# Earlier input loads, looser issue ordering at phase starts, and reshuffled projection, PSUM and query-weight preparation in a fused MLA + RWKV-7 layer

A Trainium2 kernel in Tile, reviewed for correctness before it was run.

## The reference

~~~python
import jax, jax.numpy as jnp
from jax import lax
import numpy as np
D_MODEL = 1024
BATCH = 1
SEQ = 1024
DEPTH = 1
D_MIX = D_MODEL
MLA_HEADS = 4
MLA_NOPE = 128
MLA_ROPE = 64
MLA_V = 128
MLA_WIDTH = MLA_HEADS * MLA_V
Q_LORA = 256
KV_LORA = 128
ROPE_THETA = 10000.0
Q_BLOCK = 128
RW_HEAD = 64
RW_WIDTH = D_MIX - MLA_WIDTH
RW_HEADS = RW_WIDTH // RW_HEAD
W_LORA = 64
A_LORA = 64
RW_GN_EPS = 64e-5
NORM_EPS = 1e-6
MLA_COLS = Q_LORA + KV_LORA + MLA_ROPE
RW_SHIFT_COLS = 3 * RW_WIDTH + W_LORA + A_LORA
GATE_COLS = D_MIX
D_IN = MLA_COLS + RW_SHIFT_COLS + GATE_COLS
kernel_name = 'hymba_mla_rwkv7_sandwich'
def rmsnorm(x, g):
    xf = x.astype(jnp.float32)
    y = xf * lax.rsqrt(jnp.mean(xf * xf, axis=-1, keepdims=True) + NORM_EPS)
    return (y * g.astype(jnp.float32)).astype(x.dtype)
def rope_tables(positions):
    inv_freq = ROPE_THETA ** (-jnp.arange(0, MLA_ROPE, 2, dtype=jnp.float32) / MLA_ROPE)
    ang = positions.astype(jnp.float32)[..., None] * inv_freq
    ang = jnp.concatenate([ang, ang], axis=-1)
    return jnp.cos(ang), jnp.sin(ang)
def apply_rope(x, cos, sin):
    x1, x2 = jnp.split(x, 2, axis=-1)
    rot = jnp.concatenate([-x2, x1], axis=-1)
    return (x.astype(jnp.float32) * cos + rot.astype(jnp.float32) * sin).astype(x.dtype)
def token_shift(p):
    return jnp.pad(p[:, :-1], ((0, 0), (1, 0), (0, 0)))
def mla_attention(q_nope, q_rope, k_nope, k_rope, v):
    T = q_nope.shape[1]
    scale = (MLA_NOPE + MLA_ROPE) ** -0.5
    outs = []
    for i in range(T // Q_BLOCK):
        s, e = i * Q_BLOCK, (i + 1) * Q_BLOCK
        scores = (jnp.einsum('bqhd,bkhd->bhqk', q_nope[:, s:e], k_nope[:, :e])
                  + jnp.einsum('bqhr,bkr->bhqk', q_rope[:, s:e], k_rope[:, :e])).astype(jnp.float32) * scale
        mask = (s + jnp.arange(Q_BLOCK))[:, None] >= jnp.arange(e)[None, :]
        scores = jnp.where(mask, scores, -jnp.inf)
        probs = jax.nn.softmax(scores, axis=-1).astype(v.dtype)
        outs.append(jnp.einsum('bhqk,bkhd->bqhd', probs, v[:, :e]))
    return jnp.concatenate(outs, axis=1)
def wkv7_scan(r, w, k, v, kk, a):
    B, T, H, N = r.shape
    def step(S, inp):
        r_t, w_t, k_t, v_t, kk_t, a_t = inp
        sa = jnp.einsum('bhvk,bhk->bhv', S, -kk_t)
        S = (S * w_t[:, :, None, :] + sa[..., None] * (kk_t * a_t)[:, :, None, :]
             + v_t[..., None] * k_t[:, :, None, :])
        return S, jnp.einsum('bhvk,bhk->bhv', S, r_t)
    xs = tuple(jnp.moveaxis(t.astype(jnp.float32), 1, 0) for t in (r, w, k, v, kk, a))
    S0 = jnp.zeros((B, H, N, N), jnp.float32)
    _, ys = lax.scan(step, S0, xs)
    return jnp.moveaxis(ys, 0, 1)
def setup_inputs(seed: int = 0) -> dict:
    key = jax.random.key(seed)
    ks = jax.random.split(key, 24)
    L = DEPTH
    f32 = jnp.float32
    def nrm(k, shape, scale):
        return jax.random.normal(k, shape, f32) * scale
    x = nrm(ks[0], (BATCH, SEQ, D_MODEL), 1.0)
    offset = jax.random.randint(ks[1], (BATCH, 1), 0, 4096, dtype=jnp.int32)
    positions = offset + jnp.arange(SEQ, dtype=jnp.int32)[None, :]
    return {
        'x': x,
        'positions': positions,
        'norm_pre_g': 1.0 + nrm(ks[2], (L, D_MODEL), 0.02),
        'w_in': nrm(ks[3], (L, D_MODEL, D_IN), D_MODEL ** -0.5),
        'mla_q_norm_g': 1.0 + nrm(ks[4], (L, Q_LORA), 0.02),
        'mla_w_uq': nrm(ks[5], (L, Q_LORA, MLA_HEADS * (MLA_NOPE + MLA_ROPE)), Q_LORA ** -0.5),
        'mla_kv_norm_g': 1.0 + nrm(ks[6], (L, KV_LORA), 0.02),
        'mla_w_ukv': nrm(ks[7], (L, KV_LORA, MLA_HEADS * (MLA_NOPE + MLA_V)), KV_LORA ** -0.5),
        'rw_mu': jax.random.uniform(ks[8], (L, RW_SHIFT_COLS), f32),
        'rw_w0': -2.5 + nrm(ks[9], (L, RW_WIDTH), 0.5),
        'rw_w2': nrm(ks[10], (L, W_LORA, RW_WIDTH), 0.5 * W_LORA ** -0.5),
        'rw_a0': nrm(ks[11], (L, RW_WIDTH), 0.1),
        'rw_a2': nrm(ks[12], (L, A_LORA, RW_WIDTH), 0.5 * A_LORA ** -0.5),
        'rw_k_k': 0.85 + nrm(ks[13], (L, RW_WIDTH), 0.05),
        'rw_k_a': 1.0 + nrm(ks[14], (L, RW_WIDTH), 0.05),
        'rw_r_k': nrm(ks[15], (L, RW_HEADS, RW_HEAD), 0.1),
        'rw_ln_g': 1.0 + nrm(ks[16], (L, RW_WIDTH), 0.02),
        'rw_ln_b': nrm(ks[17], (L, RW_WIDTH), 0.02),
        'w_out': nrm(ks[18], (L, D_MIX, D_MODEL), D_MIX ** -0.5),
        'norm_post_g': 1.0 + nrm(ks[19], (L, D_MODEL), 0.02),
    }
def reference(x, positions, norm_pre_g, w_in, mla_q_norm_g, mla_w_uq, mla_kv_norm_g, mla_w_ukv,
              rw_mu, rw_w0, rw_w2, rw_a0, rw_a2, rw_k_k, rw_k_a, rw_r_k, rw_ln_g, rw_ln_b,
              w_out, norm_post_g):
    B, T, _ = x.shape
    f32 = jnp.float32
    cos, sin = rope_tables(positions)
    h = x
    for l in range(DEPTH):
        u = rmsnorm(h, norm_pre_g[l])
        p = u @ w_in[l]
        p_mla, p_rw, z = jnp.split(p, [MLA_COLS, MLA_COLS + RW_SHIFT_COLS], axis=-1)
        c_q, c_kv, k_r = jnp.split(p_mla, [Q_LORA, Q_LORA + KV_LORA], axis=-1)
        q = (rmsnorm(c_q, mla_q_norm_g[l]) @ mla_w_uq[l]).reshape(B, T, MLA_HEADS, MLA_NOPE + MLA_ROPE)
        q_nope, q_rope = jnp.split(q, [MLA_NOPE], axis=-1)
        kv = (rmsnorm(c_kv, mla_kv_norm_g[l]) @ mla_w_ukv[l]).reshape(B, T, MLA_HEADS, MLA_NOPE + MLA_V)
        k_nope, v_mla = jnp.split(kv, [MLA_NOPE], axis=-1)
        q_rope = apply_rope(q_rope, cos[:, :, None, :], sin[:, :, None, :])
        k_r = apply_rope(k_r, cos, sin)
        y_mla = mla_attention(q_nope, q_rope, k_nope, k_r, v_mla).reshape(B, T, MLA_WIDTH)
        ps = p_rw + (token_shift(p_rw) - p_rw) * rw_mu[l]
        r, k, v, xw, xa = jnp.split(
            ps, [RW_WIDTH, 2 * RW_WIDTH, 3 * RW_WIDTH, 3 * RW_WIDTH + W_LORA], axis=-1)
        w_log = -jax.nn.softplus(-(rw_w0[l] + jnp.tanh(xw) @ rw_w2[l]).astype(f32)) - 0.5
        decay = jnp.exp(-jnp.exp(w_log))
        a = jax.nn.sigmoid((rw_a0[l] + xa @ rw_a2[l]).astype(f32))
        kk = (k * rw_k_k[l]).astype(f32).reshape(B, T, RW_HEADS, RW_HEAD)
        kk = kk / jnp.maximum(jnp.linalg.norm(kk, axis=-1, keepdims=True), 1e-12)
        k = k.astype(f32) * (1.0 + (a - 1.0) * rw_k_a[l].astype(f32))
        heads = lambda t: t.reshape(B, T, RW_HEADS, RW_HEAD)
        r_h, k_h, v_h = heads(r.astype(f32)), heads(k), heads(v.astype(f32))
        y = wkv7_scan(r_h, heads(decay), k_h, v_h, kk, heads(a))
        mean = jnp.mean(y, axis=-1, keepdims=True)
        var = jnp.mean(jnp.square(y - mean), axis=-1, keepdims=True)
        y = ((y - mean) * lax.rsqrt(var + RW_GN_EPS)).reshape(B, T, RW_WIDTH)
        y = y * rw_ln_g[l].astype(f32) + rw_ln_b[l].astype(f32)
        bonus = jnp.sum(r_h * k_h * rw_r_k[l].astype(f32), axis=-1, keepdims=True) * v_h
        y_rw = (y + bonus.reshape(B, T, RW_WIDTH)).astype(x.dtype)
        y_cat = jnp.concatenate([y_mla, y_rw], axis=-1) * jax.nn.silu(z)
        out = y_cat @ w_out[l]
        h = h + rmsnorm(out, norm_post_g[l])
    return h
_first_inputs = setup_inputs
def setup_inputs(seed=0):
    import zlib
    import numpy as np
    out = dict(_first_inputs(seed))
    spreads = {}
    factors = {'mla_q_norm_g': 8.0,
     'mla_kv_norm_g': 8.0,
     'rw_k_k': 3.5,
     'rw_ln_g': 4.163,
     'rw_ln_b': 4.303,
     'norm_post_g': 3.995}
    for name, (base, spread) in spreads.items():
        noise = np.random.default_rng([zlib.crc32(name.encode()), seed]).standard_normal(out[name].shape)
        drawn = base * np.exp(spread * noise) if base else spread * noise
        out[name] = __import__('jax').numpy.asarray(drawn.astype(out[name].dtype))
    for name, factor in factors.items():
        out[name] = (out[name] * factor).astype(out[name].dtype)
    return out
_narrow_inputs = setup_inputs
def setup_inputs(seed=0):
    out = dict(_narrow_inputs(seed))
    wider = {'rw_w2': 3.23, 'rw_k_k': 5.88, 'rw_ln_g': 6.87, 'rw_ln_b': 6.98, 'norm_post_g': 3.28}
    for name, times in wider.items():
        mean = out[name].mean()
        out[name] = (mean + times * (out[name] - mean)).astype(out[name].dtype)
    return out
_drawn_inputs = setup_inputs
def setup_inputs(seed=0):
    import zlib
    import numpy as np
    out = dict(_drawn_inputs(seed))
    spreads = {}
    factors = {}
    for name, (base, spread) in spreads.items():
        noise = np.random.default_rng([zlib.crc32(name.encode()), seed]).standard_normal(out[name].shape)
        drawn = base * np.exp(spread * noise) if base else spread * noise
        out[name] = __import__('jax').numpy.asarray(drawn.astype(out[name].dtype))
    for name, factor in factors.items():
        out[name] = (out[name] * factor).astype(out[name].dtype)
    return out
~~~

## The kernel before

This version passed the check below.

Parts that the change does not touch are left out, as marked.

~~~python
import contextlib
import math
import concourse.bass as bass
import concourse.tile as tile
from concourse import mybir
F32 = mybir.dt.float32
F32R = mybir.dt.float32r
BF16 = mybir.dt.bfloat16
I32 = mybir.dt.int32
AF = mybir.ActivationFunctionType
ALU = mybir.AluOpType
AX = mybir.AxisListType
PSUM = bass.MemoryType.PSUM
DRAM = bass.MemoryType.DRAM
T = 1024
D = 1024
HALF = 512
CH = 64
NCH = HALF // CH
CO_R, CO_K, CO_V, CO_X, CO_Z = 448, 960, 1472, 1984, 2112
EPS = 1e-6
GN_EPS = 64e-5
LAM = math.exp(-0.5)
SCALE = 192 ** -0.5
V_MU_R, V_MU_K, V_MU_V, V_MU_X = 0, 4, 8, 12
V_W0, V_A0, V_KK, V_KA, V_RK, V_LG, V_LB = 13, 17, 21, 25, 29, 33, 37
V_PRE, V_QG, V_KVG = 41, 49, 51
NV = 52
C_ID, C_MA, C_CA, C_BO, C_CE, C_IF = 0, 128, 256, 384, 512, 640
NC_ = 672
TWO_PI_PARTS = (6.28125, 0.001934051513671875, 1.2552365660667419e-06, 1.5893254712295857e-08)
def hymba_layer(tc, *args):
    with tc.block(name="layer", schedule_with_timeline_sim=True):
        layer(tc, *args)
def layer(tc, x, pos, w_in, w_out, w_uq, w_ukv, vecs, w2, a2, consts, post_g, out):
    nc = tc.nc
    V, S, G, PE, SP = nc.vector, nc.scalar, nc.gpsimd, nc.tensor, nc.sync
    uid = [0]
    def alloc(pool, shape, tag, dt=F32, bufs=None):
        uid[0] += 1
        kw = {} if bufs is None else {"bufs": bufs}
        return pool.tile(list(shape), dt, tag=tag, name=f"{tag}_{uid[0]}", **kw)
    def rstd(ss, scale):
# ... lines 44 to 46 left out
        return ap.to_broadcast(list(shape))
    with tc.tile_pool(name="sb", bufs=1) as cp, \
            tc.tile_pool(name="psum", bufs=2, space=PSUM) as PP, \
            tc.tile_pool(name="dr", bufs=1, space=DRAM) as dp:
        def pj(shape=(128, 512)):
            return alloc(PP, shape, "pj", bufs=4)
        def wk(shape=(128, 512)):
            return alloc(PP, shape, "wk", bufs=2)
        def chp(shape=(128, 512)):
            return alloc(PP, shape, "ch", bufs=2)
        cst = alloc(cp, (128, NC_), "cst")
        vec = alloc(cp, (128, NV), "vec")
        SP.dma_start(cst, consts)
        SP.dma_start(vec, vecs)
        ident = cst[:, C_ID:C_ID + 128]
        maskA = cst[:, C_MA:C_MA + 128]
        causal = cst[:, C_CA:C_CA + 128]
        bones = cst[:, C_BO:C_BO + 128]
        center = cst[:, C_CE:C_CE + 128]
        invf = cst[:, C_IF:C_IF + 32]
        epst = alloc(cp, (128, 2), "epst")
        V.memset(epst[:, 0:1], EPS)
        V.memset(epst[:, 1:2], GN_EPS)
        scmask = alloc(cp, (128, NCH * 65), "scmask", BF16)
        G.memset(scmask, 1.0)
        G.memset(scmask[:, 0::65], 0.0)
        mhalf = alloc(cp, (128, 2), "mhalf")
        V.memset(mhalf, -0.5)
        omm = alloc(cp, (128, 13), "omm")
        V.tensor_scalar(omm, vec[:, 0:13], -1.0, 1.0, ALU.mult, ALU.add)
        oka = alloc(cp, (128, 4), "oka")
        V.tensor_scalar(oka, vec[:, V_KA:V_KA + 4], -0.5, 1.0, ALU.mult, ALU.add)
        hka = alloc(cp, (128, 4), "hka")
        V.tensor_scalar_mul(hka, vec[:, V_KA:V_KA + 4], 0.5)
        nkk = alloc(cp, (128, 4), "nkk")
        V.tensor_scalar_mul(nkk, vec[:, V_KK:V_KK + 4], -0.5)
        hwa = alloc(cp, (128, 8), "hwa")
        V.tensor_scalar_mul(hwa, vec[:, V_W0:V_W0 + 8], 0.5)
        hln = vec[:, V_LG:V_LG + 8]
        plast = alloc(cp, (128, 13), "plast")
        V.memset(plast, 0.0)
        id2 = alloc(cp, (128, 64), "id2")
        for r in (slice(0, 64), slice(64, 128)):
            G.tensor_copy(id2[r], ident[r, r])
        Sst = alloc(cp, (128, 4, 64), "Sst")
        V.memset(Sst, 0.0)
        zs = alloc(dp, (D, T), "zs")
# ... lines 94 to 97 left out
        E = locals()
        ops = recurrence(tc, E)
        ops.update(attention(tc, E))
        done = {}
        for op in " ".join(PROGRAM).split():
            name = op.rstrip("0123456789")
            with contextlib.ExitStack() as stack:
                for first in BEHIND.get(op, "").split():
                    for ins in done[first]:
                        stack.enter_context(tc.issue_after(ins.ins))
                done[op] = ops[name](*(int(i) for i in op[len(name):]))
PROGRAM = (
    "A0 X0 Z00 P00 E00 B Z01 P01 E01 Z02 P02 E02 P03 E03 I0 M0 Z03 Z04 Z05 Y06 A1 F0 C0 N00 G00 N01 G01 T0 X1",
    "P10 Z10 E10 Z11 P11 E11 Z12 P12 E12 P13 E13 I1 F1 C1 N10 G10 N11 G11 M1 Z13 T1 Z14 Z15 Z16 Z17 U K J Q0",
    "Q1 Q2 Q3 S",
)
BEHIND = {"X0": "A0", "F0": "A1", "Z11": "C0", "U": "F1", "S": "U", "B": "E00"}
def recurrence(tc, E):
    nc = tc.nc
    V, S, G, PE, SP = nc.vector, nc.scalar, nc.gpsimd, nc.tensor, nc.sync
    alloc, bc = E["alloc"], E["bc"]
    vec, omm, oka, hka, nkk, hwa, hln, plast, Sst = (
        E[k] for k in ("vec", "omm", "oka", "hka", "nkk", "hwa", "hln", "plast", "Sst"))
    ident, maskA, bones, center, scmask, id2 = (E[k] for k in ("ident", "maskA", "bones", "center", "scmask", "id2"))
    epst, x, w_in, w2, a2 = (E[k] for k in ("epst", "x", "w_in", "w2", "a2"))
    zs, yrw, cTd, krd, bvd = (E[k] for k in ("zs", "yrw", "cTd", "krd", "bvd"))
    P1, pj, wk, chp = E["cp"], E["pj"], E["wk"], E["chp"]
    def col(c):
        return vec[:, c:c + 1]
    ev = (slice(0, 64), slice(64, 128))
    le = [(l, e) for l in range(2) for e in range(2)]
    uH = alloc(P1, (128, 8, HALF), "uH", F32R)
    uL = alloc(P1, (128, 8, HALF), "uL", F32R)
    def stage_a(h):
        XT = (("v", "sq"), ("sg", "cs"), ("a", "k"), ("kf", "r"))
        for pr in range(2):
            xs = []
            for q in range(2):
                t = h * 4 + pr * 2 + q
                xh = [alloc(P1, (128, 512), XT[pr * 2 + q][i]) for i in range(2)]
                ss = alloc(P1, (128, 2), "ss1", bufs=4)
                for i in range(2):
                    SP.dma_start(xh[i], x[t * 128:(t + 1) * 128, i * 512:(i + 1) * 512])
                    junk = alloc(P1, (128, 512), "q", BF16)
                    S.activation(junk, xh[i], AF.Square, accum_out=ss[:, i:i + 1])
                G.tensor_tensor(ss[:, 0:1], ss[:, 0:1], ss[:, 1:2], ALU.add)
                norm = E["rstd"](ss[:, 0:1], 1.0 / D)
                for i in range(2):
                    if h:
                        S.activation(xh[i], xh[i], AF.Copy, scale=ss[:, 0:1])
                    else:
                        V.tensor_scalar(xh[i], xh[i], ss[:, 0:1], 1.0, ALU.mult, ALU.mult)
                xs.append(xh)
            for k2 in range(4):
                ps = pj((128, 2, 256))
                for kk in range(2):
                    kb = k2 * 2 + kk
                    for q in range(2):
                        turned = PE.transpose(ps[:, kk, q * 128:(q + 1) * 128], xs[q][kb // 4][:, (kb % 4) * 128:(kb % 4 + 1) * 128], ident)
                for kk in range(2):
                    kb = k2 * 2 + kk
                    sl = slice(pr * 256, pr * 256 + 256)
                    S.activation(uH[:, kb, sl], ps[:, kk], AF.Copy, scale=col(V_PRE + kb))
                    V.scalar_tensor_tensor(uL[:, kb, sl], ps[:, kk], col(V_PRE + kb),
                                           uH[:, kb, sl].bitcast(F32), ALU.mult, ALU.subtract)
        return norm, turned
    def load_w(src, shape):
        wf = alloc(P1, shape, "wf", bufs=3)
        SP.dma_start(wf, src)
        w_ = alloc(P1, (shape[0], 2) + shape[1:], "w", F32R, bufs=2)
        wh, wl = w_[:, 0], w_[:, 1]
        S.copy(wh, wf)
        n = shape[1]
        for i in range(0, n, max(1, n // 4)):
            sl = slice(i, i + max(1, n // 4))
            if shape[2] > 256:
                for j in range(0, shape[2], 224):
                    js = slice(j, j + 224)
                    G.tensor_tensor(wl[:, sl, js], wf[:, sl, js], wh[:, sl, js].bitcast(F32), ALU.subtract)
            else:
                G.tensor_tensor(wl[:, sl], wf[:, sl], wh[:, sl].bitcast(F32), ALU.subtract)
        return wh, wl
    def proj(c0):
        wh, wl = load_w(w_in[:, c0:c0 + 128].rearrange("(k p) n -> p k n", p=128), (128, 8, 128))
        ps = pj()
        n = 0
        for kb in range(8):
            for w_, u_ in ((wh, uH), (wh, uL), (wl, uH)):
                PE.matmul(ps, w_[:, kb], u_[:, kb], start=(n == 0), stop=(n == 23))
                n += 1
        return ps
    def shifted(ps, vi, tag, bufs):
        o = alloc(P1, (128, 512), tag, bufs=bufs)
        S.activation(o, ps, AF.Copy, scale=omm[:, vi:vi + 1])
        V.scalar_tensor_tensor(o[:, 1:512], ps[:, 0:511], col(vi), o[:, 1:512], ALU.mult, ALU.add)
        S.activation(o[:, 0:1], plast[:, vi:vi + 1], AF.Identity, bias=o[:, 0:1], scale=col(vi))
        S.copy(plast[:, vi:vi + 1], ps[:, 511:512])
        return o
    def lora_load():
        lorat = alloc(P1, (128, 4, 512), "lora", F32R)
        lora.update(w=(lorat[:, 0], lorat[:, 1]), a=(lorat[:, 2], lorat[:, 3]))
        for nm, src in (("w", w2), ("a", a2)):
            wf = alloc(P1, (128, 512), "wf", bufs=3)
            SP.dma_start(wf[0:64], src)
            SP.dma_start(wf[64:128], src)
            wh, wl = lora[nm]
            G.tensor_scalar(wh, wf, 1.0, 1.0, ALU.mult, ALU.mult)
            G.tensor_tensor(wl, wf, wh.bitcast(F32), ALU.subtract)
    def lora_in(h):
        px = shifted(proj(CO_X), V_MU_X, "v", 1)
        th = alloc(P1, (128, 512), "sq")
        S.activation(th[0:64], px[0:64], AF.Tanh)
        xw = alloc(P1, (128, 512), "xw", F32R)
        xa = alloc(P1, (128, 512), "xa", F32R)
        V.tensor_copy(xw[0:64], th[0:64])
        V.tensor_tensor(xw[64:128], th[0:64], xw[0:64].bitcast(F32), ALU.subtract)
        V.tensor_copy(xa[64:128], px[64:128])
        V.tensor_tensor(xa[0:64], px[64:128], xa[64:128].bitcast(F32), ALU.subtract)
        xx[h] = xw, xa
    def lora_mm(nm, xx, cb):
        wh, wl = lora[nm]
        ps = pj()
        PE.matmul(ps, wh[:, cb * 128:(cb + 1) * 128], xx, start=True, stop=False)
        PE.matmul(ps, wl[:, cb * 128:(cb + 1) * 128], xx, start=False, stop=True)
        return ps
    def half_tiles(h):
        AB = alloc(P1, (128, 2, 2, NCH, 128), "AB")
        gs = [dict(
            LS=alloc(P1, (128, 2, NCH, 2, 128), "LS", bufs=2),
            BK=alloc(P1, (128, 2, NCH, 2, 64), "BK", bufs=2),
            AB=AB[:, :, g],
            SV=alloc(P1, (128, NCH, 2, 2, 64), "SV", bufs=2),
        ) for g in range(2)]
        return dict(
            g=gs, AB=AB,
            Dg=alloc(P1, (128, 4, NCH), "Dg", bufs=2),
            sa=alloc(E["dp"], (2, 2, 2, 2, NCH, 32, 32), f"sa{h}"),
        )
    def prep(h, xx, cb, gt):
        LS, Dg = gt["g"][cb // 2]["LS"][:, cb % 2], gt["Dg"][:, cb]
        xw, xa = xx
        pw = lora_mm("w", xw, cb)
        sg = alloc(P1, (128, NCH, 65), "sg")
        G.memset(sg[:, :, 0:1], 0.0)
        S.activation(sg[:, :, 1:65], pw.rearrange("p (c t) -> p c t", t=64), AF.Tanh, bias=hwa[:, cb:cb + 1], scale=0.5)
        G.tensor_scalar(sg[:, :, 1:65], sg[:, :, 1:65], 0.5, 0.5, ALU.mult, ALU.add)
        pa = lora_mm("a", xa, cb)
        a = alloc(P1, (128, 512), "a")
        S.activation(a, pa, AF.Tanh, bias=hwa[:, 4 + cb:5 + cb], scale=0.5)
        cs = alloc(P1, (128, NCH, 65), "cs")
        V.tensor_tensor_scan(cs.rearrange("p c t -> p (c t)"), scmask, sg.rearrange("p c t -> p (c t)"),
                             0.0, ALU.mult, ALU.add)
        Ed = sg
        S.activation(Ed, cs, AF.Exp, scale=-LAM)
        Ei = cs[:, :, 1:65]
        S.activation(Ei, Ei, AF.Exp, scale=LAM)
        V.tensor_copy(Dg, Ed[:, :, 64])
        k = shifted(proj(CO_K + cb * 128), V_MU_K + cb, "k", 1)
        sq = alloc(P1, (128, 512), "sq")
        S.activation(sq, k, AF.Square, scale=col(V_KK + cb))
        kf = alloc(P1, (128, 512), "kf")
        G.tensor_scalar(kf, a, hka[:, cb:cb + 1], oka[:, cb:cb + 1], ALU.mult, ALU.add)
        V.tensor_tensor(kf, k, kf, ALU.mult)
        aE = a
        V.scalar_tensor_tensor(aE.rearrange("p (c t) -> p c t", t=64), a.rearrange("p (c t) -> p c t", t=64), 1.0, Ei,
                               ALU.add, ALU.mult)
        pl = alloc(P1, (128, NCH, 3, 64), "pl")
        k3 = k.rearrange("p (c t) -> p c t", t=64)
        V.scalar_tensor_tensor(pl[:, :, 1], k3, nkk[:, cb:cb + 1], aE.rearrange("p (c t) -> p c t", t=64),
                               ALU.mult, ALU.mult)
        kf3 = kf.rearrange("p (c t) -> p c t", t=64)
        V.tensor_tensor(pl[0:64, :, 2], kf3[0:64], Ei[0:64], ALU.mult)
        V.tensor_tensor(pl[64:128, :, 0], kf3[64:128], Ei[64:128], ALU.mult)
        for e in range(2):
            r = slice(e * 64, e * 64 + 64)
            V.scalar_tensor_tensor(LS[r, :, e, 0:64], k3[r], vec[r, V_KK + cb:V_KK + cb + 1], Ed[r, :, 0:64],
                                   ALU.mult, ALU.mult)
        rr = shifted(proj(CO_R + cb * 128), V_MU_R + cb, "r", 1)
        r3 = rr.rearrange("p (c t) -> p c t", t=64)
        for e in range(2):
            r = slice(e * 64, e * 64 + 64)
            V.tensor_tensor(LS[r, :, e, 64:128], r3[r], Ed[r, :, 1:65], ALU.mult)
        rk = alloc(P1, (128, 512), "q")
        V.scalar_tensor_tensor(rk, rr, col(V_RK + cb), kf, ALU.mult, ALU.mult)
        pss = wk((128, 4, 2))
        for w_ in range(4):
            PE.matmul(pss[:, w_], sq[:, w_ * 128:(w_ + 1) * 128], bones[:, 0::64], start=True, stop=True)
        rt = alloc(P1, (128, 4, 2), "rt", bufs=2)
        V.tensor_scalar_max(rt, pss, 1e-24)
        V.reciprocal(rt, rt)
        rn = alloc(P1, (128, NCH), "rn", bufs=2)
        for e in range(2):
            for i in range(2):
                S.copy(rn[e * 64:e * 64 + 64, i::2], rt[i * 64:i * 64 + 64, :, e])
        rs = alloc(P1, (128, NCH, 2), "rs", bufs=2)
        G.memset(rs, 1.0)
# ... lines 294 to 296 left out
        for c4 in range(0, NCH, 4):
# ... lines 298 to 300 left out
            mks.append(mk)
        v = shifted(proj(CO_V + cb * 128), V_MU_V + cb, "v", 1)
        return dict(rs=rs, mks=mks, rk=rk, v=v, pl=pl)
    def units(h, cb, gt, made):
        l = cb % 2
        LS, BK, AB = (gt["g"][cb // 2][k][:, l] for k in ("LS", "BK", "AB"))
        SV, Dg = gt["g"][cb // 2]["SV"][:, :, :, l], gt["Dg"][:, cb]
        rs, mks, rk, v, pl = (made[k] for k in ("rs", "mks", "rk", "v", "pl"))
        for c4 in range(0, NCH, 4):
            mk = mks[c4 // 4]
            pE = [wk((128, 4, 128)) for _ in range(2)]
            with tc.manual_schedule(engines={PE.engine}):
                for ci in range(4):
                    for e in range(2):
                        PE.matmul(pE[e][:, ci], pl[ev[e], c4 + ci, 1 - e:3 - e].rearrange("p a b -> p (a b)"),
                                  LS[ev[e], c4 + ci, e, :], start=True, stop=True)
            for e in range(2):
                r, o = slice(e * 64, e * 64 + 64), slice(64 - e * 64, 128 - e * 64)
                V.tensor_tensor(AB[r, c4:c4 + 4], pE[e][r], mk[r], ALU.mult)
                V.tensor_tensor(LS[o, c4:c4 + 4, e, :], pE[e][o],
                                bc(maskA[o].unsqueeze(1), (64, 4, 128)), ALU.mult)
        dD = alloc(P1, (128, NCH, 64), "r")
        G.tensor_tensor(dD, bc(id2.unsqueeze(1), (128, NCH, 64)), bc(Dg.unsqueeze(2), (128, NCH, 64)), ALU.mult)
        pB = [wk((128, NCH, 64)) for _ in range(2)]
        with tc.manual_schedule(engines={PE.engine}):
            for c in range(NCH):
                for e in range(2):
                    PE.matmul(pB[e][:, c], pl[ev[e], c, 1 - e:3 - e].rearrange("p a b -> p (a b)"), dD[ev[e], c],
                              start=True, stop=True)
        for e in range(2):
            V.tensor_tensor(BK[:, :, e], pB[e], bc(rs[:, :, e:e + 1], (128, NCH, 64)), ALU.mult)
        for e in range(2):
            for b in range(2):
                p0 = e * 64 + b * 32
                SP.dma_start(gt["sa"][e, b, l, cb // 2].rearrange("c j t -> j c t"),
                             AB[p0:p0 + 32, :, b * 32:b * 32 + 32])
        pb = pj()
        PE.matmul(pb, bones, rk, start=True, stop=True)
        bv = alloc(P1, (128, 512), "st", bufs=2)
        end = V.tensor_tensor(bv, pb, v, ALU.mult)
        SP.dma_start(bvd[h, cb], bv)
        pv = wk((128, 4, 128))
        for w_ in range(4):
            PE.matmul(pv[:, w_], v[:, w_ * 128:(w_ + 1) * 128], center, start=True, stop=True)
        S.copy(SV[64:128, 0::2, 0, :], pv[0:64, :, 0:64])
        V.tensor_copy(SV[64:128, 1::2, 0, :], pv[64:128, :, 0:64])
        S.copy(SV[0:64, 0::2, 1, :], pv[0:64, :, 64:128])
        V.tensor_copy(SV[0:64, 1::2, 1, :], pv[64:128, :, 64:128])
        return (end,)
    def inverse(h, gt):
        sa = gt["sa"]
        sx = alloc(E["dp"], (2, 2, 2, 2, NCH, 32, 32), f"sx{h}")
        st = alloc(E["dp"], (2, 2, 2, 2, NCH, 32, 32), f"st{h}")
        rows = "e b l g c i j -> (e b l g c) i j"
        XA = alloc(P1, (128, 2, 1024), "XA")
        X = XA[:, 0].rearrange("p (i c) -> p i c", c=32)
# ... lines 357 to 370 left out
        FX = alloc(P1, (128, 2048), "XA")
# ... lines 372 to 385 left out
    def finish(h, gt):
        X1, X2T, F = gt["XF"]
        for g in range(2):
            AB = gt["g"][g]["AB"]
            pF = chp((128, NCH, 32))
            for c in range(NCH):
                for l, e in le:
                    q = (e * 2 + l) * 32
                    r = slice(e * 64, e * 64 + 32)
                    PE.matmul(pF[q:q + 32, c], AB[r, l, c, 32:64], X1[r, l, g, c], start=True, stop=True)
            V.tensor_copy(F[:, g], pF)
            for l in range(2):
                pG = chp((128, NCH, 32))
                for c in range(NCH):
                    for e in range(2):
                        q = slice((e * 2 + l) * 32, (e * 2 + l) * 32 + 32)
                        PE.matmul(pG[e * 64:e * 64 + 32, c], F[q, g, c], X2T[q, g, c], start=True, stop=True)
                ends = (V.tensor_copy(AB[0:32, l, :, 32:64], pG[0:32]), S.copy(AB[64:96, l, :, 32:64], pG[64:96]))
        return ends
    def chain(h, gt):
# ... lines 406 to 410 left out
        for c in range(NCH):
# ... lines 412 to 414 left out
            SD = [alloc(P1, (128, 2, 64), "SD", bufs=2) for _ in range(2)]
# ... lines 416 to 460 left out
    def outputs(h, g, gt):
        SV = gt["g"][g]["SV"]
# ... lines 463 to 512 left out
    def zgate(h, b0, b1):
        for b in range(b0, b1):
            ps = proj(CO_Z + b * 128)
            zt = alloc(P1, (128, 512), "st", bufs=2)
            S.activation(zt, ps, AF.Silu)
            SP.dma_start(zs[b * 128:(b + 1) * 128, h * HALF:(h + 1) * HALF], zt)
    def zgate2(h, b0):
        ws = [load_w(w_in[:, CO_Z + b * 128:CO_Z + b * 128 + 128].rearrange("(k p) n -> p k n", p=128), (128, 8, 128))
              for b in (b0, b0 + 1)]
        pss = [pj(), pj()]
        for i in range(2):
            tk = slice(i * 256, i * 256 + 256)
            for (wh, wl), ps in zip(ws, pss):
                n = 0
                for kb in range(8):
                    for w_, u_ in ((wh, uH), (wh, uL), (wl, uH)):
                        PE.matmul(ps[:, tk], w_[:, kb], u_[:, kb, tk], start=(n == 0), stop=(n == 23))
                        n += 1
        for b, ps in zip((b0, b0 + 1), pss):
            zt = alloc(P1, (128, 512), "st", bufs=2)
            S.activation(zt, ps, AF.Silu)
            SP.dma_start(zs[b * 128:(b + 1) * 128, h * HALF:(h + 1) * HALF], zt)
    lora, xx, gts, cqs, made = {}, {}, {}, {}, {}
    def op_a(h):
        return stage_a(h)
    def op_x(h):
        if h == 0:
            lora_load()
        lora_in(h)
    def op_p(h, cb):
        if cb == 0:
            gts[h] = half_tiles(h)
        made[h, cb] = prep(h, xx[h], cb, gts[h])
    def op_e(h, cb):
        return units(h, cb, gts[h], made[h, cb])
    def op_m(h):
        cqs[h] = mla_in(h)
# ... lines 550 to 555 left out
def attention(tc, E):
    nc = tc.nc
    V, S, G, PE, SP = nc.vector, nc.scalar, nc.gpsimd, nc.tensor, nc.sync
    alloc, bc = E["alloc"], E["bc"]
    hln, epst, ident, causal, invf, vec = (E[k] for k in ("hln", "epst", "ident", "causal", "invf", "vec"))
    x, pos, w_out, w_uq, w_ukv, post_g, out = (E[k] for k in ("x", "pos", "w_out", "w_uq", "w_ukv", "post_g", "out"))
    zs, yrw, cTd, krd = (E[k] for k in ("zs", "yrw", "cTd", "krd"))
    P2, pj, wk, chp = E["cp"], E["pj"], E["wk"], E["chp"]
    def split(dst_h, dst_l, src, eng_h=None, eng_l=None):
        if eng_h is S:
            S.copy(dst_h, src)
        else:
            G.tensor_scalar(dst_h, src, 1.0, 1.0, ALU.mult, ALU.mult)
        (eng_l or V).tensor_tensor(dst_l, src, dst_h.bitcast(F32), ALU.subtract)
    def scaled(dst_h, dst_l, src, c):
        G.tensor_scalar(dst_h, src, vec[:, c:c + 1], 1.0, ALU.mult, ALU.mult)
        V.scalar_tensor_tensor(dst_l, src, vec[:, c:c + 1], dst_h.bitcast(F32), ALU.mult, ALU.subtract)
    identr = causalr = sint = cost = None
    cqH = cqL = ckH = ckL = uqH = uqL = ukH = ukL = krT = None
    def op_b():
        nonlocal identr, causalr, sint, cost
        identr = alloc(P2, (128, 128), "identr", F32R)
        causalr = alloc(P2, (128, 128), "causalr", F32R)
        S.copy(identr, ident)
        S.copy(causalr, causal)
        posi = alloc(P2, (128, 8), "posi", I32)
        SP.dma_start(posi, pos)
        posf = alloc(P2, (128, 8), "posf")
        V.tensor_copy(posf, posi)
# ... lines 585 to 590 left out
        MAGIC = 12582912.0
# ... lines 592 to 594 left out
        for part in TWO_PI_PARTS:
            V.scalar_tensor_tensor(ang, kq, -part, ang, ALU.mult, ALU.add)
        def wrap(dst, src, off):
            V.tensor_scalar_add(dst, src, off)
            V.tensor_scalar(kq, dst, math.pi, -2 * math.pi, ALU.is_gt, ALU.mult)
            V.tensor_tensor(dst, dst, kq, ALU.add)
            V.tensor_scalar(kq, dst, -math.pi, 2 * math.pi, ALU.is_lt, ALU.mult)
            V.tensor_tensor(dst, dst, kq, ALU.add)
            V.tensor_scalar(dst, dst, 3.1415925, -3.1415925, ALU.min, ALU.max)
            S.activation(dst, dst, AF.Sin)
        wrap(sint, ang, 0.0)
        wrap(cost, ang, math.pi / 2)
    def op_u():
        nonlocal cqH, cqL, ckH, ckL, uqH, uqL, ukH, ukL
        cqt = alloc(P2, (128, 2, 2, T), "uH", F32R)
        kvt = alloc(P2, (128, 4, T), "uL", F32R)
        cqH, cqL, ckH, ckL, ukH, ukL = cqt[:, 0], cqt[:, 1], kvt[:, 0], kvt[:, 1], kvt[:, 2], kvt[:, 3]
        for h in range(2):
            sl = slice(h * HALF, (h + 1) * HALF)
            for p_, (c_, k_) in enumerate(((cqH, ckH), (cqL, ckL))):
                G.dma_start(c_[:, :, sl], cTd[h, :, p_, 0:2])
                G.dma_start(k_[:, sl], cTd[h, :, p_, 2])
        uqH = alloc(P2, (128, 2, 768), "pl", F32R)
        uqL = alloc(P2, (128, 2, 768), "lora", F32R)
        for kb in range(2):
            for i in range(2):
                sl = slice(i * 384, (i + 1) * 384)
                wf = alloc(P2, (128, 384), "cq", bufs=4)
                SP.dma_start(wf, w_uq[kb * 128:(kb + 1) * 128, sl])
                scaled(uqH[:, kb, sl], uqL[:, kb, sl], wf, V_QG + kb)
        for i in range(4):
            sl = slice(i * 256, (i + 1) * 256)
            wf = alloc(P2, (128, 256), "cq", bufs=4)
            end = SP.dma_start(wf, w_ukv[:, sl])
            scaled(ukH[:, sl], ukL[:, sl], wf, V_KVG)
        return (end,)
    def op_k():
        nonlocal krT
        krt = alloc(P2, (128, 8, 64), "a")
        for h in range(2):
            SP.dma_start(krt[:, h * 4:h * 4 + 4], krd[h])
        kro = alloc(P2, (128, 8, 64), "k")
        rope(kro, krt, cost, sint)
        kh = alloc(P2, (128, 8, 64), "kf")
        krT = alloc(P2, (128, 2, T), "XA", F32R)
        S.copy(kh.bitcast(F32R), kro)
        V.tensor_tensor(kro, kro, kh, ALU.subtract)
        for p_, src in enumerate((kh, kro)):
            for t4 in range(2):
                ps = pj((64, 512))
                for t in range(4):
                    PE.transpose(ps[:, t * 128:(t + 1) * 128], src[:, t4 * 4 + t], ident)
                S.copy(krT[0:64, p_, t4 * 512:(t4 + 1) * 512], ps)
                V.tensor_copy(krT[64:128, p_, t4 * 512:(t4 + 1) * 512], ps)
    def rope(dst, src, cs, sn):
        tt = alloc(P2, (128, 512), "xw")
        t1, t2 = (tt[:, i * 256:i * 256 + 256] for i in range(2))
        if len(src.shape) == 4:
            t1, t2 = (t_.rearrange("p (u h c) -> p u h c", u=src.shape[1], c=32) for t_ in (t1, t2))
        else:
            t1, t2 = (t_.rearrange("p (h c) -> p h c", c=32) for t_ in (t1, t2))
        for d0, s0, s1, op in ((0, 0, 32, ALU.subtract), (32, 32, 0, ALU.add)):
            V.tensor_tensor(t1, src[..., s0:s0 + 32], cs, ALU.mult)
            V.tensor_tensor(t2, src[..., s1:s1 + 32], sn, ALU.mult)
            V.tensor_tensor(dst[..., d0:d0 + 32], t1, t2, op)
    qrT = {}
    def op_q(t2):
        uqr_h = uqH.rearrange("p k (h c) -> p k h c", c=192)
        uqr_l = uqL.rearrange("p k (h c) -> p k h c", c=192)
        ps = pj((128, 2, 4, 64))
        for u in range(2):
            t = t2 * 2 + u
            tk = slice(t * 128, (t + 1) * 128)
            n = 0
            for kb in range(2):
                for l_, r_ in ((cqH, uqr_h), (cqH, uqr_l), (cqL, uqr_h)):
                    PE.matmul(ps[:, u], l_[:, kb, tk], r_[:, kb, :, 128:192], start=(n == 0), stop=(n == 5))
                    n += 1
        if t2 == 0:
            for hd, tags in enumerate((("a", "sq"), ("k", "sg"), ("kf", "r"), ("cs", "v"))):
                qrT[hd] = [alloc(P2, (128, 512), tag, F32R) for tag in tags]
        qo = alloc(P2, (128, 8, 64), "xa")
        cs_, sn_ = (bc(x_[:, t2 * 2:t2 * 2 + 2].unsqueeze(2), (128, 2, 4, 32)) for x_ in (cost, sint))
        rope(qo.rearrange("p (u h) c -> p u h c", h=4), ps, cs_, sn_)
        qs = alloc(P2, (128, 8, 2, 64), "wf", bufs=3)
        S.activation(qs[:, :, 0].bitcast(F32R), qo, AF.Copy, scale=-SCALE)
        V.scalar_tensor_tensor(qs[:, :, 1], qo, -SCALE, qs[:, :, 0], ALU.mult, ALU.subtract)
        for u in range(2):
            pt = pj((128, 4, 128))
            t = t2 * 2 + u
            for hd in range(4):
# ... lines 686 to 729 left out
    def scores(hd, i, qkv):
# ... lines 731 to 759 left out
        return pr
    def turn(i, pr, PH, PL):
        for b0 in range(0, i + 1, 4):
            nb = min(4, i + 1 - b0)
# ... lines 764 to 806 left out
    def mla_part(t):
# ... lines 808 to 811 left out
        return w_
    def out_mm(po, w_, k0):
        for nb in range(2):
            ns = slice(nb * 512, (nb + 1) * 512)
            for k in range(4):
                oH, oL = wo[(4 if k0 == 0 else 0) + k]
                for n, (l_, r_) in enumerate(((w_[:, 0, k], oH), (w_[:, 0, k], oL), (w_[:, 1, k], oH))):
                    PE.matmul(po[nb], l_, r_[:, ns], start=(k0 == 0 and k == 0 and n == 0),
                              stop=(k0 == 4 and k == 3 and n == 2), skip_group_check=True)
    qkv = [None] * 4
    def op_j():
        qkv[0] = project(0)
    def op_s():
        prs, pp = {}, {}
        lows.append(alloc(P2, (128, 2, 8, 256), "AB", F32R))
        D1, D2 = 2, 3
        for n in range(32 + D2):
# ... lines 829 to 835 left out
            if 0 <= n - D1 < 32:
                hd, i = divmod(n - D1, 8)
                if i % 2 == 0:
                    pp[hd, i // 2] = (alloc(P2, (128, 8, 256), "BK", F32R, bufs=2),
                                      lows[0][:, i // 2 % 2])
                turn(i, prs.pop(n - D1), *pp[hd, i // 2])
            if 0 <= n - D2 < 32 and (n - D2) % 2:
                hd, i = divmod(n - D2, 8)
                if n - D2 == 17:
                    values(2)
                mix(hd, i // 2, vts[hd], *pp.pop((hd, i // 2)))
            if n == 22:
                load_wo(4, 2, "uH", 1, G, G)
# ... lines 849 to 856 left out
        for t in range(8):
            tk = slice(t * 128, (t + 1) * 128)
            po = [pj(), pj()]
            out_mm(po, rw_in(t), 0)
            out_mm(po, mla_part(t), 4)
            xr = alloc(P2, (128, D), "wf", bufs=3)
            SP.dma_start(xr, x[tk, :])
            ss = alloc(P2, (128, 2), "oss", bufs=2)
            o = rows[t % 3]
            for nb in range(2):
                ns = slice(nb * 512, (nb + 1) * 512)
                junk = alloc(P2, (128, 512), "cq", BF16, bufs=4)
                S.activation(junk, po[nb], AF.Square, accum_out=ss[:, nb:nb + 1])
                V.tensor_tensor(o[:, ns], po[nb], pg[:, ns], ALU.mult)
            V.tensor_tensor(ss[:, 0:1], ss[:, 0:1], ss[:, 1:2], ALU.add)
            S.activation(ss[:, 0:1], ss[:, 0:1], AF.Sqrt, bias=epst[:, 0:1], scale=1.0 / D)
            V.reciprocal(ss[:, 0:1], ss[:, 0:1])
            for nb in range(2):
                ns = slice(nb * 512, (nb + 1) * 512)
                V.scalar_tensor_tensor(o[:, ns], o[:, ns], ss[:, 0:1], xr[:, ns], ALU.mult, ALU.add)
                SP.dma_start(out[tk, ns], o[:, ns])
    return {"B": op_b, "U": op_u, "K": op_k, "J": op_j, "Q": op_q, "S": op_s}
INV_FREQ = [
    1.0, 0.7498942017555237, 0.5623413324356079, 0.4216965138912201, 0.3162277638912201, 0.23713737726211548,
    0.17782793939113617, 0.1333521455526352, 0.10000000149011612, 0.0749894231557846, 0.05623413249850273,
    0.04216964915394783, 0.03162277489900589, 0.023713737726211548, 0.017782794311642647, 0.013335213996469975,
    0.009999999776482582, 0.007498942315578461, 0.005623413249850273, 0.0042169648222625256, 0.003162277629598975,
    0.0023713738191872835, 0.0017782794311642647, 0.0013335214462131262, 0.0010000000474974513, 0.0007498941849917173,
    0.000562341301701963, 0.0004216965171508491, 0.0003162277571391314, 0.00023713737027719617, 0.00017782794020604342,
    0.0001333521504420787]
def _constants():
    import numpy as np
    c = np.zeros((128, NC_), np.float32)
    p = np.arange(128)
    c[:, C_ID:C_ID + 128] = np.eye(128)
    j, t = (p % 64)[:, None], np.arange(64)[None, :]
    c[:, C_MA:C_MA + 64] = j < t
    c[:, C_MA + 64:C_MA + 128] = j <= t
    c[:, C_CA:C_CA + 128] = np.where(p[:, None] >= p[None, :], 0.0, 1e30)
    same = (p[:, None] // 64) == (p[None, :] // 64)
    c[:, C_BO:C_BO + 128] = same
    c[:, C_CE:C_CE + 128] = np.eye(128) - same / 64.0
    c[:, C_IF:C_IF + 32] = np.array(INV_FREQ, np.float32)[None, :]
    return c
def _arrays(inputs):
# ... lines 902 to 915 left out
    return {
        "x": g["x"][0], "pos": g["positions"].reshape(8, 128).T, "w_in": w_in, "w_out": w_out,
        "w_uq": g["mla_w_uq"][0], "w_ukv": g["mla_w_ukv"][0], "vecs": vecs, "w2": g["rw_w2"][0], "a2": g["rw_a2"][0],
        "consts": _constants(), "post_g": g["norm_post_g"][0],
    }
def kernel(**inputs):
# ... lines 922 to 928 left out
    for name, a in _arrays(inputs).items():
        a = _np.ascontiguousarray(a)
        arrays[f"in_{name}_dram"] = a
        args.append(nc.dram_tensor(f"in_{name}_dram", a.shape, _mybir.dt.from_np(a.dtype), kind="ExternalInput").ap())
    o = nc.dram_tensor("out_0_dram", (T, D), _mybir.dt.float32, kind="ExternalOutput").ap()
    with _tile.TileContext(nc) as tc:
        hymba_layer(tc, *args, o)
    r = _run(nc, [arrays], core_ids=[0])
    return r.results[0]["out_0_dram"].reshape(1, T, D)
~~~

## The change

The change shortens idle stretches in the schedule. The first two row tiles of `x` are requested before the constants, the first key projection runs ahead of the LoRA matmuls, and ops that waited for all of a stage's transposes now wait only for its first half. The value-centering matmuls move from the `wk` PSUM tag to `pj`, and the bonus matmul is queued behind the `pB` group. Query up-projection weights get their own op `W`, issued before the last gate blocks, with the scaling and splitting moved off the Vector engine.

~~~diff
--- before.py
+++ after.py
@@ -55,8 +55,14 @@
         def chp(shape=(128, 512)):
             return alloc(PP, shape, "ch", bufs=2)
         cst = alloc(cp, (128, NC_), "cst")
         vec = alloc(cp, (128, NV), "vec")
+        def load_x(t):
+            xh = [alloc(cp, (128, 512), tag) for tag in (("v", "sq"), ("sg", "cs"), ("a", "k"), ("kf", "r"))[t % 4]]
+            for i in range(2):
+                SP.dma_start(xh[i], x[t * 128:(t + 1) * 128, i * 512:(i + 1) * 512])
+            return xh
+        xs = {t: load_x(t) for t in range(2)}
         SP.dma_start(cst, consts)
         SP.dma_start(vec, vecs)
         ident = cst[:, C_ID:C_ID + 128]
         maskA = cst[:, C_MA:C_MA + 128]
@@ -107,12 +113,12 @@
                         stack.enter_context(tc.issue_after(ins.ins))
                 done[op] = ops[name](*(int(i) for i in op[len(name):]))
 PROGRAM = (
     "A0 X0 Z00 P00 E00 B Z01 P01 E01 Z02 P02 E02 P03 E03 I0 M0 Z03 Z04 Z05 Y06 A1 F0 C0 N00 G00 N01 G01 T0 X1",
-    "P10 Z10 E10 Z11 P11 E11 Z12 P12 E12 P13 E13 I1 F1 C1 N10 G10 N11 G11 M1 Z13 T1 Z14 Z15 Z16 Z17 U K J Q0",
+    "P10 Z10 E10 Z11 P11 E11 Z12 P12 E12 P13 E13 I1 F1 C1 N10 G10 N11 G11 M1 Z13 T1 W Z14 Z15 Z16 Z17 U K J Q0",
     "Q1 Q2 Q3 S",
 )
-BEHIND = {"X0": "A0", "F0": "A1", "Z11": "C0", "U": "F1", "S": "U", "B": "E00"}
+BEHIND = {"X0": "A0", "F0": "A1", "Z11": "C0", "K": "F1", "S": "U", "B": "E00"}
 def recurrence(tc, E):
     nc = tc.nc
     V, S, G, PE, SP = nc.vector, nc.scalar, nc.gpsimd, nc.tensor, nc.sync
     alloc, bc = E["alloc"], E["bc"]
@@ -128,17 +134,16 @@
     le = [(l, e) for l in range(2) for e in range(2)]
     uH = alloc(P1, (128, 8, HALF), "uH", F32R)
     uL = alloc(P1, (128, 8, HALF), "uL", F32R)
     def stage_a(h):
-        XT = (("v", "sq"), ("sg", "cs"), ("a", "k"), ("kf", "r"))
+        first = None
         for pr in range(2):
             xs = []
             for q in range(2):
                 t = h * 4 + pr * 2 + q
-                xh = [alloc(P1, (128, 512), XT[pr * 2 + q][i]) for i in range(2)]
+                xh = E["xs"].pop(t, None) or E["load_x"](t)
                 ss = alloc(P1, (128, 2), "ss1", bufs=4)
                 for i in range(2):
-                    SP.dma_start(xh[i], x[t * 128:(t + 1) * 128, i * 512:(i + 1) * 512])
                     junk = alloc(P1, (128, 512), "q", BF16)
                     S.activation(junk, xh[i], AF.Square, accum_out=ss[:, i:i + 1])
                 G.tensor_tensor(ss[:, 0:1], ss[:, 0:1], ss[:, 1:2], ALU.add)
                 norm = E["rstd"](ss[:, 0:1], 1.0 / D)
@@ -159,9 +164,11 @@
                     sl = slice(pr * 256, pr * 256 + 256)
                     S.activation(uH[:, kb, sl], ps[:, kk], AF.Copy, scale=col(V_PRE + kb))
                     V.scalar_tensor_tensor(uL[:, kb, sl], ps[:, kk], col(V_PRE + kb),
                                            uH[:, kb, sl].bitcast(F32), ALU.mult, ALU.subtract)
-        return norm, turned
+            first = first or turned
+        return norm, first
+    keys = [None]
     def load_w(src, shape):
         wf = alloc(P1, shape, "wf", bufs=3)
         SP.dma_start(wf, src)
         w_ = alloc(P1, (shape[0], 2) + shape[1:], "w", F32R, bufs=2)
@@ -182,9 +189,9 @@
         ps = pj()
         n = 0
         for kb in range(8):
             for w_, u_ in ((wh, uH), (wh, uL), (wl, uH)):
-                PE.matmul(ps, w_[:, kb], u_[:, kb], start=(n == 0), stop=(n == 23))
+                keys[0] = PE.matmul(ps, w_[:, kb], u_[:, kb], start=(n == 0), stop=(n == 23))
                 n += 1
         return ps
     def shifted(ps, vi, tag, bufs):
         o = alloc(P1, (128, 512), tag, bufs=bufs)
@@ -235,9 +242,15 @@
         )
     def prep(h, xx, cb, gt):
         LS, Dg = gt["g"][cb // 2]["LS"][:, cb % 2], gt["Dg"][:, cb]
         xw, xa = xx
-        pw = lora_mm("w", xw, cb)
+        pk = proj(CO_K + cb * 128) if (h, cb) == (0, 0) else None
+        if pk is not None:
+            stack = tc.issue_after(keys[0].ins)
+        else:
+            stack = contextlib.nullcontext()
+        with stack:
+            pw = lora_mm("w", xw, cb)
         sg = alloc(P1, (128, NCH, 65), "sg")
         G.memset(sg[:, :, 0:1], 0.0)
         S.activation(sg[:, :, 1:65], pw.rearrange("p (c t) -> p c t", t=64), AF.Tanh, bias=hwa[:, cb:cb + 1], scale=0.5)
         G.tensor_scalar(sg[:, :, 1:65], sg[:, :, 1:65], 0.5, 0.5, ALU.mult, ALU.add)
@@ -251,9 +264,9 @@
         S.activation(Ed, cs, AF.Exp, scale=-LAM)
         Ei = cs[:, :, 1:65]
         S.activation(Ei, Ei, AF.Exp, scale=LAM)
         V.tensor_copy(Dg, Ed[:, :, 64])
-        k = shifted(proj(CO_K + cb * 128), V_MU_K + cb, "k", 1)
+        k = shifted(proj(CO_K + cb * 128) if pk is None else pk, V_MU_K + cb, "k", 1)
         sq = alloc(P1, (128, 512), "sq")
         S.activation(sq, k, AF.Square, scale=col(V_KK + cb))
         kf = alloc(P1, (128, 512), "kf")
         G.tensor_scalar(kf, a, hka[:, cb:cb + 1], oka[:, cb:cb + 1], ALU.mult, ALU.add)
@@ -324,23 +337,24 @@
         pB = [wk((128, NCH, 64)) for _ in range(2)]
         with tc.manual_schedule(engines={PE.engine}):
             for c in range(NCH):
                 for e in range(2):
-                    PE.matmul(pB[e][:, c], pl[ev[e], c, 1 - e:3 - e].rearrange("p a b -> p (a b)"), dD[ev[e], c],
-                              start=True, stop=True)
+                    turned = PE.matmul(pB[e][:, c], pl[ev[e], c, 1 - e:3 - e].rearrange("p a b -> p (a b)"), dD[ev[e], c],
+                                       start=True, stop=True)
         for e in range(2):
             V.tensor_tensor(BK[:, :, e], pB[e], bc(rs[:, :, e:e + 1], (128, NCH, 64)), ALU.mult)
         for e in range(2):
             for b in range(2):
                 p0 = e * 64 + b * 32
                 SP.dma_start(gt["sa"][e, b, l, cb // 2].rearrange("c j t -> j c t"),
                              AB[p0:p0 + 32, :, b * 32:b * 32 + 32])
         pb = pj()
-        PE.matmul(pb, bones, rk, start=True, stop=True)
+        with tc.issue_after(turned.ins):
+            PE.matmul(pb, bones, rk, start=True, stop=True)
         bv = alloc(P1, (128, 512), "st", bufs=2)
         end = V.tensor_tensor(bv, pb, v, ALU.mult)
         SP.dma_start(bvd[h, cb], bv)
-        pv = wk((128, 4, 128))
+        pv = pj((128, 4, 128))
         for w_ in range(4):
             PE.matmul(pv[:, w_], v[:, w_ * 128:(w_ + 1) * 128], center, start=True, stop=True)
         S.copy(SV[64:128, 0::2, 0, :], pv[0:64, :, 0:64])
         V.tensor_copy(SV[64:128, 1::2, 0, :], pv[64:128, :, 0:64])
@@ -567,10 +581,11 @@
         else:
             G.tensor_scalar(dst_h, src, 1.0, 1.0, ALU.mult, ALU.mult)
         (eng_l or V).tensor_tensor(dst_l, src, dst_h.bitcast(F32), ALU.subtract)
     def scaled(dst_h, dst_l, src, c):
-        G.tensor_scalar(dst_h, src, vec[:, c:c + 1], 1.0, ALU.mult, ALU.mult)
-        V.scalar_tensor_tensor(dst_l, src, vec[:, c:c + 1], dst_h.bitcast(F32), ALU.mult, ALU.subtract)
+        G.tensor_scalar(src, src, vec[:, c:c + 1], 1.0, ALU.mult, ALU.mult)
+        S.copy(dst_h, src)
+        G.tensor_tensor(dst_l, src, dst_h.bitcast(F32), ALU.subtract)
     identr = causalr = sint = cost = None
     cqH = cqL = ckH = ckL = uqH = uqL = ukH = ukL = krT = None
     def op_b():
         nonlocal identr, causalr, sint, cost
@@ -603,26 +618,28 @@
             V.tensor_scalar(dst, dst, 3.1415925, -3.1415925, ALU.min, ALU.max)
             S.activation(dst, dst, AF.Sin)
         wrap(sint, ang, 0.0)
         wrap(cost, ang, math.pi / 2)
+    def op_w():
+        nonlocal uqH, uqL
+        uqH = alloc(P2, (128, 2, 768), "pl", F32R)
+        uqL = alloc(P2, (128, 2, 768), "lora", F32R)
+        for kb in range(2):
+            for i in range(2):
+                sl = slice(i * 384, (i + 1) * 384)
+                wf = alloc(P2, (128, 384), "cq", bufs=4)
+                SP.dma_start(wf, w_uq[kb * 128:(kb + 1) * 128, sl])
+                scaled(uqH[:, kb, sl], uqL[:, kb, sl], wf, V_QG + kb)
     def op_u():
-        nonlocal cqH, cqL, ckH, ckL, uqH, uqL, ukH, ukL
+        nonlocal cqH, cqL, ckH, ckL, ukH, ukL
         cqt = alloc(P2, (128, 2, 2, T), "uH", F32R)
         kvt = alloc(P2, (128, 4, T), "uL", F32R)
         cqH, cqL, ckH, ckL, ukH, ukL = cqt[:, 0], cqt[:, 1], kvt[:, 0], kvt[:, 1], kvt[:, 2], kvt[:, 3]
         for h in range(2):
             sl = slice(h * HALF, (h + 1) * HALF)
             for p_, (c_, k_) in enumerate(((cqH, ckH), (cqL, ckL))):
                 G.dma_start(c_[:, :, sl], cTd[h, :, p_, 0:2])
                 G.dma_start(k_[:, sl], cTd[h, :, p_, 2])
-        uqH = alloc(P2, (128, 2, 768), "pl", F32R)
-        uqL = alloc(P2, (128, 2, 768), "lora", F32R)
-        for kb in range(2):
-            for i in range(2):
-                sl = slice(i * 384, (i + 1) * 384)
-                wf = alloc(P2, (128, 384), "cq", bufs=4)
-                SP.dma_start(wf, w_uq[kb * 128:(kb + 1) * 128, sl])
-                scaled(uqH[:, kb, sl], uqL[:, kb, sl], wf, V_QG + kb)
         for i in range(4):
             sl = slice(i * 256, (i + 1) * 256)
             wf = alloc(P2, (128, 256), "cq", bufs=4)
             end = SP.dma_start(wf, w_ukv[:, sl])
@@ -874,9 +891,9 @@
             for nb in range(2):
                 ns = slice(nb * 512, (nb + 1) * 512)
                 V.scalar_tensor_tensor(o[:, ns], o[:, ns], ss[:, 0:1], xr[:, ns], ALU.mult, ALU.add)
                 SP.dma_start(out[tk, ns], o[:, ns])
-    return {"B": op_b, "U": op_u, "K": op_k, "J": op_j, "Q": op_q, "S": op_s}
+    return {"B": op_b, "W": op_w, "U": op_u, "K": op_k, "J": op_j, "Q": op_q, "S": op_s}
 INV_FREQ = [
     1.0, 0.7498942017555237, 0.5623413324356079, 0.4216965138912201, 0.3162277638912201, 0.23713737726211548,
     0.17782793939113617, 0.1333521455526352, 0.10000000149011612, 0.0749894231557846, 0.05623413249850273,
     0.04216964915394783, 0.03162277489900589, 0.023713737726211548, 0.017782794311642647, 0.013335213996469975,
~~~

## The check

The check is the build for the chip, then a run in the instruction-level simulator with its race detector on. The run must end, and the outputs must be finite and agree with the reference within bounds. The ways it can end:

A. it passes
B. a data race: two accesses to the same memory (SBUF, PSUM or DRAM) that nothing orders, a PSUM bank conflict among them
C. a semaphore race: a wait that different increments can meet, or an increment or clear that is not ordered with a wait and can change what the wait sees
D. deadlock or hang: instructions wait on each other for ever, whether the build finds the cycle, the simulator stops, or the run times out
E. NaN or inf turns up in an output or on the way
F. wrong values: finite, but they differ from the reference by more than the check allows
G. a read of memory that was never written or still holds another tile's data, or an access out of bounds
H. the build refuses the kernel: no space, an operand or instruction that the hardware rules do not allow, or a check of the builder such as low-precision accumulation
I. the chip stops the program with an error

## The review, before the run

Tile derives the semaphores. The risks are therefore slot lifetimes, ordering edges that point the wrong way, Python scoping and changed arithmetic.

**Hoisted loads.** `xs = {t: load_x(t) for t in range(2)}` writes tags `v`, `sq`, `sg` and `cs`, one slot each. The next tiles of those tags in program order belong to X0 and P00, after A0 has read these. `E = locals()` comes later, so `E["xs"]` and `E["load_x"]` exist. `pop(t, None) or E["load_x"](t)` yields a non-empty list for t=0,1 and loads for t=2..7. The index `t % 4` gives the same tags as `XT[pr * 2 + q]`. Safe.

**`first` in place of the last transpose.** X0 and F0 now sit behind an earlier PE instruction. X0's matmuls read `u_[:, kb]` over all 512 columns, so the data dependency on both halves of `uH` and `uL` remains. The edge was only a scheduling hint. F0 reads `XF` and `AB`, which A1 does not write. Safe.

**Early key projection.** In program order `pk` is live together with `pw` and then with `pa`, which is two of four `pj` slots at a time. `shifted` then consumes `pk` before the R projection is written. `lora_mm` uses no `w` or `wf` tile, so those tags see the same traffic. `keys[0]` is set inside the `proj` just called, so the edge points backwards. Other (h, cb) pairs take the `nullcontext` path and still call `proj` at the old place.

**`pb` behind `turned`.** `turned` is the last `pB` matmul. It needs two `wk` slots, `pl` and `dD`, all produced earlier in program order. `rk` (tag `q`) is held a little longer, but its next writer is later in the code. No cycle.

**`pv` in `pj`.** Shape (128, 4, 128) fp32 is 2 KiB, one bank. The total stays 4+2+2 = 8 banks. Each of the four matmuls is `start=True, stop=True` on its own columns. The Trainium skill's "PSUM — Partial Sum Buffer" says a start clears written-bits over the bank and leaves the data, so nothing is lost without accumulation.

In the second half `pv` can hold a `pj` slot while its `SV` slot waits for the first half's outputs. Any `pj` tiles of those outputs come earlier in code order and already have slots, so this stalls at worst.

**Op W.** `uqH` takes `pl` (2·768 = 1536 words, equal to 8·3·64). `uqL` takes `lora` (1536 of 2048). The last `pl` reader is E13 and the last `lora` reader is P13, both before W. Only Z14 to Z17 now lie between W and U, and `zgate` uses `wf`, `w`, `pj` and `st`. Nothing reclaims `pl`, `lora` or a live `cq` tile. W follows T1, so the `cq` tiles of M1 have their readers behind them. `nonlocal uqH, uqL` is declared in `op_w`, and the ops table has `"W"`.

**`scaled`.** The product is rounded to fp32 in place, `S.copy` rounds to float32r, and GpSimd subtracts. `load_w` already uses this copy and subtract pair. The high plus low sum keeps the same precision. All operands are in SBUF, so GpSimd is legal. The in-place write and both reads share one `wf` tile and are tracked.

**`BEHIND`.** `"K": "F1"` points backwards, and `done["F1"]` was already consumed by U in this form. U still returns `(end,)` for S. U no longer issues Vector work, so dropping its edge to F1 loses only a scheduling hint. The `uH` and `uL` slots still wait for Z17.

**Least trusted place.** The edge into a matmul inside `manual_schedule`, combined with `pv` joining the ordered `pj` queue, is the likeliest new chance of a scheduler refusal or slot cycle. Every edge and tag order follows program order, and program order itself fits the slots of the tags that this change touches, so no cycle was found.

Chances: A 88%, B 2%, C 1%, D 4%, E 0.5%, F 1.5%, G 1%, H 1.5%, I 0.5%.

Forecast: A

## The result

The version passed the check.

## An earlier try

An earlier version of this change was refused by the build:

~~~text
ValueError: I-5139: Engine Pool is invalid for TensorScalarPtr instruction. Must be DVE. A scalar_tensor_tensor runs only on the Vector engine (DVE), and the compiler refuses the program. Use nc.vector.scalar_tensor_tensor
  line 34, in hymba_layer: layer(tc, *args)
  line 114, in layer: done[op] = ops[name](*(int(i) for i in op[len(name):]))
  line 630, in op_w: scaled(uqH[:, kb, sl], uqL[:, kb, sl], wf, V_QG + kb)
  line 586, in scaled: G.scalar_tensor_tensor(dst_l, src, vec[:, c:c + 1], dst_h.bitcast(F32), ALU.mult, ALU.subtract)
~~~

From that version to this one:

~~~diff
--- before.py
+++ after.py
@@ -576,20 +576,21 @@
     zs, yrw, cTd, krd = (E[k] for k in ("zs", "yrw", "cTd", "krd"))
     P2, pj, wk, chp = E["cp"], E["pj"], E["wk"], E["chp"]
     def split(dst_h, dst_l, src, eng_h=None, eng_l=None):
         if eng_h is S:
             S.copy(dst_h, src)
         else:
             G.tensor_scalar(dst_h, src, 1.0, 1.0, ALU.mult, ALU.mult)
         (eng_l or V).tensor_tensor(dst_l, src, dst_h.bitcast(F32), ALU.subtract)
     def scaled(dst_h, dst_l, src, c):
-        S.activation(dst_h, src, AF.Copy, scale=vec[:, c:c + 1])
-        G.scalar_tensor_tensor(dst_l, src, vec[:, c:c + 1], dst_h.bitcast(F32), ALU.mult, ALU.subtract)
+        G.tensor_scalar(src, src, vec[:, c:c + 1], 1.0, ALU.mult, ALU.mult)
+        S.copy(dst_h, src)
+        G.tensor_tensor(dst_l, src, dst_h.bitcast(F32), ALU.subtract)
     identr = causalr = sint = cost = None
     cqH = cqL = ckH = ckL = uqH = uqL = ukH = ukL = krT = None
     def op_b():
         nonlocal identr, causalr, sint, cost
         identr = alloc(P2, (128, 128), "identr", F32R)
         causalr = alloc(P2, (128, 128), "causalr", F32R)
         S.copy(identr, ident)
         S.copy(causalr, causal)
         posi = alloc(P2, (128, 8), "posi", I32)
~~~

## Which parts matter

Each of these was run through the same check:

- the change without its part at lines 255 to 338 (from `k = shifted(proj(CO_K + cb * 128), V_MU_K + cb, "k", 1)`) of the kernel before: passed the check

## Why

The change passed. Its arithmetic edits compute the same quantities up to rounding, and its scheduling edits leave the data dependencies in place.

**Weight split.** The earlier try decides what the engines accept here. It used `G.scalar_tensor_tensor(...)` in `scaled`, and the build stopped with `Engine Pool is invalid for TensorScalarPtr instruction. Must be DVE`.

The passing form uses three permitted instructions: `G.tensor_scalar(src, src, vec[:, c:c + 1], 1.0, ALU.mult, ALU.mult)`, `S.copy(dst_h, src)` and `G.tensor_tensor(dst_l, src, dst_h.bitcast(F32), ALU.subtract)`. The copy and the subtraction must see the scaled value, which the in-place write gives them. If the product went elsewhere and those two lines still read the unscaled `src`, high plus low would equal the unscaled weight. With `mla_q_norm_g` multiplied by 8 in the inputs, that would be grossly wrong (not run).

**Early key projection.** `pk` is written in code before `pw` and `pa`, so in code order no more than those three `pj` tiles, of four slots, are in use before `pk` is read. `keys[0]` is set inside the `proj` call just made, so `tc.issue_after(keys[0].ins)` points backwards.

One run left out lines 255 to 338. There `pk` was computed, never read, and the projection was done again at the old place. It passed, so correctness does not depend on reusing `pk`.

**`pb` behind `turned`.** The same run dropped this edge and passed. The edge shapes the schedule; the data dependencies order `pb`.

**`pv` in `pj`.** This line stayed changed in both passing runs. The tile has the same size and the bank count is unchanged at 4 + 2 + 2. Each of the four matmuls is `start=True, stop=True` on its own 128 columns. The Trainium skill's "PSUM — Partial Sum Buffer" says a start clears written-bits over the bank, not data, so finished columns survive. ScalarE reads `pv[0:64]` and VectorE reads `pv[64:128]`, which are different quadrants.

**`first` in place of the last transpose.** X0's TensorE instructions may now issue once the first half of A0's transposes is out; the edge to `norm` is unchanged. Its matmuls still read `uH[:, kb]` and `uL[:, kb]` over all 512 columns, so they wait for both halves. F0 is tied to A1 in the same way and reads none of A1's tiles in the shown code, so against A1's second half it did lose its order; the shown code gives it no need of one.

**Hoisted loads.** `load_x` takes `v`, `sq`, `sg` and `cs` for tiles 0 and 1, and A0 reads them before X0 and P00 allocate those tags. `pop(t, None)` prevents a second load of the same tile.

**Op W.** `uqH` takes tag `pl` and `uqL` takes tag `lora`. In the shown code their last earlier users are E13 and P13, both ahead of W in `PROGRAM`. The sizes fit: 1536 words in `pl`'s 1536, and 1536 in `lora`'s 2048. Without `nonlocal uqH, uqL` in `op_w`, the later ops would find None in those names; in the shown code `op_q` calls `rearrange` on them (not run).

**`BEHIND`.** `"K": "F1"` refers to an op already finished in code order. U loses its edge, but its `uH` and `uL` tiles still wait for the last gate block that reads the old ones.

**What is not settled.** The body of `mla_in` and most of `chain` and `outputs`, among others, are left out, so tag use there rests on the pass. The earlier try stopped while op W was being traced, so it says nothing about slots or values. Apart from lines 255 to 338, no other part was removed alone.

## On a chip

The pass does not show that the looser ordering saves time on a chip, nor that a chip rounds to float32r exactly as the simulator does; nothing shown settles either. If Tile ever let two engines read one quadrant of `pv` together, the Trainium skill's "PSUM — Partial Sum Buffer" says the hardware raises an error; the row split of the copies in the code avoids that.

## The review in hindsight

The forecast was right. The deciding step was checking each new edge and tag in code order: "Every edge and tag order follows program order, and program order itself fits the slots". The run without lines 255 to 338 agrees that the `pb` edge, which the review trusted least together with the move of `pv`, is not needed for correctness.

Two steps were weaker than they read. "All operands are in SBUF, so GpSimd is legal" is not a sufficient test, since the earlier try also kept its operands in SBUF and was refused for the kind of instruction. The better argument was the precedent, half of which the review gave: the old `scaled` already issued that `G.tensor_scalar` form, and `load_w` already paired `S.copy` with a GpSimd subtract.

"U no longer issues Vector work, so dropping its edge to F1 loses only a scheduling hint" overlooks that F1's `ends` also hold an `S.copy` and that U now issues `S.copy` through `scaled`. The old U issued no ScalarE work in the shown code, but had the edge stayed it would have held those new copies behind F1, so the drop concerns ScalarE as well. The conclusion stands, because U touches none of F1's tiles in the shown code.

## What to carry to other kernels

When work moves from one engine to another, check that the new engine accepts that kind of instruction as well as its operands; the refused `G.scalar_tensor_tensor` had legal memory and the wrong engine. When an issue-order edge is loosened or dropped, ask whether a data dependency still orders the same accesses. When an allocation is hoisted or an op is split, list the earlier and later users of each tag in code order and compare sizes and slot counts.
